# A change to a kernel

A Trainium2 kernel in raw Bass. Each change is traced through the code before it is run; then its result is given, and at the end why.

## The inputs

From the reference program:

~~~python
D_MODEL = 2048
BATCH = 1
SEQ = 256
DEPTH = 1
D_MIX = D_MODEL
NSA_HEADS = 8
NSA_KV_HEADS = 2
NSA_GROUP = NSA_HEADS // NSA_KV_HEADS
NSA_HEAD_DIM = 128
NSA_WIDTH = NSA_HEADS * NSA_HEAD_DIM
NSA_KV_WIDTH = NSA_KV_HEADS * NSA_HEAD_DIM
CMP_BLOCK = 32
CMP_STRIDE = 16
SLC_BLOCK = 64
SLC_TOP_N = 16
WINDOW = 512
SLC_QBLK = 64
WIN_QBLK = 128
RWKV_WIDTH = D_MIX - NSA_WIDTH
RWKV_HEAD_DIM = 64
RWKV_HEADS = RWKV_WIDTH // RWKV_HEAD_DIM
DECAY_LORA = 64
AAA_LORA = 64
SHIFT_COLS = 3 * RWKV_WIDTH + DECAY_LORA + AAA_LORA
NUM_BUCKETS = 32
MAX_DISTANCE = 1024
NORM_EPS = 1e-6
RWKV_GN_EPS = 64e-5
COL_Q = NSA_WIDTH
COL_KV = 6 * NSA_KV_WIDTH
COL_GATE = 3 * NSA_HEADS
COL_ZA = NSA_WIDTH
COL_ZB = RWKV_WIDTH
IN_COLS = COL_Q + COL_KV + COL_GATE + COL_ZA + SHIFT_COLS + COL_ZB
DEPTH_2 = 2
CHUNK = 64
Q_BLOCK = 128
N_MIXERS = 4
EPS = 1e-6
NEG_INF = -1e30
A_WIDTH = D_MODEL
A_HEADS = 16
A_HEAD_DIM = A_WIDTH // (2 * A_HEADS)
T5_BUCKETS = 32
T5_MAX_DIST = 128
B_HEADS = 4
def setup_inputs(seed=0):
    out = dict(first_inputs(seed))
    for name, value in second_inputs(seed + 1).items():
        if name != "x":
            out[name + "_2"] = value
    return out
def setup_inputs(seed=0):
    import zlib
    import numpy as np
    out = dict(_drawn_inputs(seed))
    spreads = {}
    factors = {'cmp_pos_k': 8.0,
     'rwkv_ln_b': 2.71,
     'a_qk_g_2': 5.78,
     'a_lambda_2': 5.82,
     'a_subln_g_2': 7.053,
     'b_gate_bias_2': 3.388,
     'b_out_g_2': 7.303}
    for name, (base, spread) in spreads.items():
        noise = np.random.default_rng([zlib.crc32(name.encode()), seed]).standard_normal(out[name].shape)
        drawn = base * np.exp(spread * noise) if base else spread * noise
        out[name] = __import__('jax').numpy.asarray(drawn.astype(out[name].dtype))
    for name, factor in factors.items():
        out[name] = (out[name] * factor).astype(out[name].dtype)
    return out
~~~

## The kernel

This version passes the check below. Parts that the changes do not touch are left out, as marked.

~~~python
import math
from contextlib import ExitStack
import numpy as np
import concourse.bass as bass
from concourse import mybir
F32 = mybir.dt.float32
F32R = mybir.dt.float32r
ACT = mybir.ActivationFunctionType
ALU = mybir.AluOpType
AX = mybir.AxisListType.X
P = 128
S = 256
NT = S // P
D = 2048
KT = D // P
PIECES = 4
HEAD, LATE = 4, 10
KP = KT // PIECES
NEG = -1e30
# ... lines 20 to 24 left out
T2_Q, T2_K, T2_G, T2_V = 0, 16, 32, 48
T3_Q, T3_K, T3_LR, T3_G, T3_V = 0, 8, 16, 32, 48
NCMP, OWN = 15, 7
CMP_BLOCK, CMP_STRIDE = 32, 16
NSA_H, DIFF_H = 8, 16
# ... lines 30 to 32 left out
K_ID, K_ONE, K_BLK, K_LOW, K_UP, K_UPI, K_LV1T, K_LV = 0, 128, 256, 384, 512, 640, 768, 896
# ... lines 34 to 50 left out
    for lv in range(5):
        b, j = 2 << lv, np.arange(LQ_W[lv])[None, :]
        col = j if lv < ODD else j // b * 2 * b + b + j % b
# ... lines 54 to 57 left out
    for tt in range(NT):
        end = np.arange(NCMP) * CMP_STRIDE + CMP_BLOCK - 1
# ... lines 60 to 62 left out
    return np.concatenate([np.asarray(c, np.float32) for c in cols], axis=1)
# ... lines 64 to 67 left out
    return np.concatenate([halves, whole], axis=1).astype(np.float32)
def half_sums(k, pe, n, rows, out, sq, first, last):
    at = K_WIN2 + 62 - 2 * n
# ... lines 71 to 85 left out
def view(ap, dims):
    return bass.AP(ap.tensor, ap.offset, [list(ap.ap[0])] + [list(d) for d in dims])
# ... lines 88 to 93 left out
def semaphores(nc, ctx, prefix, names):
    sems = [ctx.enter_context(nc.semaphore(f"{prefix}_{n}")) for n in names.split()]
    def clear():
        nums = sorted(s.num for s in sems)
        while nums:
            n = 1
            while n < len(nums) and nums[n] == nums[0] + n:
                n += 1
            nc.gpsimd.sem_clear(range(nums[0], nums[0] + n))
            nums = nums[n:]
    ctx.callback(clear)
    return sems
def sbuf(nc, ctx, name, shape, dt=F32):
    return ctx.enter_context(nc.sbuf_tensor(name, shape, dt))
RAW, RING, LEAD = 6, 4, 3
ODD = 2
CW = 256
# ... lines 111 to 128 left out
        kind, at, width = plan[c]
        k0, nk, c0, n = part(kind, width, q)
# ... lines 131 to 134 left out
def tiles(kind, col, n):
    return [(kind if WIDE else "T", (col + CW * j,), CW) for j in range(n)]
def one_tile(kind, col):
    return [(kind if WIDE else "T", (col,), P)]
def toks(col, n):
    if LONG:
        return [("V", (col + 2 * CW * j,), 2 * CW) for j in range(n // 2)]
    return [("tok", (col + CW * j,), CW) for j in range(n)]
class Gemm:
    def __init__(self, k, weights, plan, places, final, head=0):
        self.k, self.weights, self.following, self.head = k, weights, None, head
        self.chunks = [dict(kind=kind, width=width, dst=dst, after=after)
                       for (kind, _, width), (dst, after) in zip(plan, places, strict=True)]
        self.p0, self.c0 = k.pieces, k.chunks
# ... lines 149 to 155 left out
        self.starts, at = [], 0
        for c, _ in self.order:
# ... lines 158 to 160 left out
        self.units, self.sums, self.firsts, self.out = [], [], [], []
# ... lines 162 to 178 left out
    def end(self, c):
        return self.starts[self.last[c] + 1] if self.last[c] + 1 < self.n else self.slots
# ... lines 181 to 184 left out
        _, nk, _, n = part(self.chunks[c]["kind"], self.chunks[c]["width"], q)
        return nk * n
    def bank(self, c, u=0):
        return self.k.ps[:, c if 2 <= c < self.head else G_BANK + (self.units[c] + u) % 2, :]
    def free(self, pe, c, u=0):
        n = self.units[c] + u - 2
        if n >= 0 and not 2 <= c < self.head:
            pe.wait_ge(*self.k.released[n])
    def load(self, e, upto):
        k = self.k
        while self.loaded < min(upto, self.n):
            i = self.loaded
            p, m = self.p0 + i, self.elements(i)
            if p >= RAW:
                e.wait_ge(k.lo_made, p - RAW + 1)
            e.dma_start(k.raw[:, p % RAW, 0:m], self.weights[i, :, 0:m]).then_inc(k.raw_in[p % RAW], 16)
            self.loaded += 1
# ... lines 202 to 212 left out
    def piece(self, pe, i):
        k, p, (c, q) = self.k, self.p0 + i, self.order[i]
        spec = self.chunks[c]
        kind, w = spec["kind"], spec["width"]
        k0, nk, _, n = part(kind, w, q)
# ... lines 218 to 224 left out
        if kind == "V":
            for tt in range(NT):
                if q == 0 and tt:
                    self.free(pe, c, tt)
                ts, os = slice(tt * P, tt * P + P), self.bank(c, tt)
# ... lines 230 to 241 left out
        for kk in range(nk if kind != "V" else 0):
# ... lines 243 to 262 left out
            else:
                o = self.bank(c)
                for tt in range(NT):
# ... lines 266 to 268 left out
                    ts = slice(tt * P, tt * P + P)
# ... lines 270 to 274 left out
    def done(self, e, c, u=None):
        k, spec = self.k, self.chunks[c]
        if u == 0 and spec["kind"] == "V":
            e.wait_ge(k.tok_half, self.firsts[c] + 1)
        elif u is not None and spec["kind"] == "W":
            e.wait_ge(k.piece_used, self.p0 + self.first[c] + 2 * u + 2)
        else:
            e.wait_ge(k.piece_used, self.p0 + self.last[c] + 1)
    def pe(self, pe, first=0, upto=None):
        for i in range(first, self.n if upto is None else upto):
            yield from self.piece(pe, i)
    def act(self, act, evac, made=0, first=0, upto=None):
        return self.side(lambda g, i: g.hi(act, i), evac, made, first, upto)
    def dve(self, dve, evac, made=0, first=0, upto=None):
# ... lines 289 to 293 left out
        kind = self.chunks[c]["kind"]
# ... lines 295 to 297 left out
        elif i in self.last:
            evac(c, int(kind == "V"))
    def side(self, split, evac, made, first, upto):
        for i in range(first, self.n if upto is None else upto):
# ... lines 302 to 311 left out
            end = self.starts[i + 1] if i + 1 < self.n else self.slots
# ... lines 313 to 319 left out
def merged(slots, stages, at, s0=0):
    n = 0
    for s, _ in enumerate(slots, s0):
# ... lines 323 to 326 left out
def advance(steps, n):
    for _ in range(n):
        next(steps)
def drained(steps):
    for _ in steps:
        pass
def scaled_evac(k, g, dve, c, u):
    spec = g.chunks[c]
# ... lines 335 to 339 left out
    if spec["kind"] == "W":
        dst = spec["dst"][:, u, :]
# ... lines 342 to 349 left out
    k.nc.vector.tensor_tensor(spec["dst"], g.bank(c)[:, 0:nt * S].rearrange("p (j t) -> p j t", j=nt),
                              view(k.rsb[:, 0:1], [[0, nt], [1, S]]), ALU.mult).then_inc(k.evac_d, 1)
def token_evac(k, g, act, c, u):
    spec = g.chunks[c]
# ... lines 354 to 364 left out
def woven(slots, stages, at, s0=0):
    n = 0
    for s, _ in enumerate(slots, s0):
# ... lines 368 to 372 left out
NSA_A, NSA_WAIT = 5, 60
def nsa_slots(at):
    now = at[FINISHED] + NSA_WAIT
# ... lines 376 to 379 left out
    for _ in range(NSA_H):
# ... lines 381 to 383 left out
class SparseMixer:
# ... lines 385 to 394 left out
        self.sc = ar[:, 0:2304].rearrange("p (b r n) -> p b r n", b=3, r=2)
# ... lines 396 to 398 left out
        self.bias_a = ar[:, 8192:8192 + NSA_A * 3 * P].rearrange("p (h n) -> p h n", h=NSA_A)
        self.bias_b = room[:, 2304:2304 + (NSA_H - NSA_A) * 3 * P].rearrange("p (h n) -> p h n", h=NSA_H - NSA_A)
# ... lines 401 to 413 left out
    def table(self, h):
        return self.bias_a[:, h, :] if h < NSA_A else self.bias_b[:, h - NSA_A, :]
    def loads(self, sp, g, done):
# ... lines 417 to 425 left out
        parts_a = toeplitz_parts(k, sp, self.bias_a, 0, NSA_A, self.bi)
        parts_b = toeplitz_parts(k, sp, self.bias_b, NSA_A, NSA_H - NSA_A, self.bi)
# ... lines 428 to 432 left out
    def pe_stages(self, pe):
        k = self.k
        ident = k.con[:, K_ID:K_ID + P]
# ... lines 436 to 442 left out
        def turned(n):
            pe.wait_ge(self.hr, 2)
            pe.transpose(k.ps[:, 4 + n, 256:256 + 2 * NCMP], self.hidt[self.own[n], :],
                         ident[self.own[n], self.own[n]]).then_inc(self.hd, 1)
# ... lines 447 to 462 left out
        def turn(h):
            pe.wait_ge(self.nrm, 4 * h + 4)
            if h:
                pe.wait_ge(self.pte, h)
            for br in range(2):
                for b in range(3):
                    mm = pe.transpose(k.ps[:, 2 + br, b * P:(b + 1) * P],
                                      self.sc[:, h % 3, br, b * P:(b + 1) * P], ident)
            mm.then_inc(self.tpd, 1)
# ... lines 472 to 487 left out
        for tt in range(NT):
# ... lines 489 to 515 left out
        for tt in range(NT):
# ... lines 517 to 547 left out
    def act_stages(self, act):
        k, nc = self.k, self.k.nc
        def exps(h):
            act.wait_ge(self.nm2, 2 * h + 2)
            for br in range(2):
                for tt in range(NT):
                    rows = slice(P, 3 * P) if tt else slice(0, P)
# ... lines 555 to 567 left out
        for tt in range(NT):
# ... lines 569 to 624 left out
    def dve_stages(self, dve):
# ... lines 626 to 628 left out
        def before(h):
# ... lines 630 to 636 left out
            for tt in range(NT):
                rows = slice(P, 3 * P) if tt else slice(0, P)
                nc.vector.tensor_reduce(st[:, h, 0, :, tt], self.sc[:, h % 3, :, rows], AX, ALU.max,
                                        negate=True).then_inc(self.nm2, 1)
        def after(h):
# ... lines 642 to 647 left out
            for br in range(2):
                for tt in range(NT):
                    rows = slice(P, 3 * P) if tt else slice(0, P)
# ... lines 651 to 659 left out
        for n, (t, row) in enumerate(((T_KC, B_POSK), (T_VC, B_POSV))):
# ... lines 661 to 671 left out
        for tt, n in enumerate((OWN, NCMP)):
# ... lines 673 to 698 left out
        for tt in range(NT):
# ... lines 700 to 746 left out
def first_plan():
    def rows(base, hh):
        return tiles("W", C_ZA + (8 + base + 4 * hh) * P, 2)
    out = one_tile("T", C_ZA + 32 * P)
# ... lines 751 to 765 left out
def stage_slots(g):
    end = g.end
    at = [end(0) + 14, end(0) + 17, end(0) + 22]
    for hh in range(2):
        c = R_RVK + 6 * hh
        now = max(at[-1] + 2, end(c) + 2)
        at.append(now)
        waits = (end(c + 1), 0, 0, 0, end(c + 2), end(c + 3), 0, 0, 0, end(c + 4), 0, 0, 0, end(c + 5), 0, 0, 0)
        for after, gap in zip(waits, PREPARE_GAPS[hh]):
# ... lines 775 to 780 left out
        for _ in range(4):
# ... lines 782 to 786 left out
def first_layer(k, a, g, xt, following):
    nc = k.nc
    con = k.con
    ident, one, blk = (con[:, c:c + P] for c in (K_ID, K_ONE, K_BLK))
# ... lines 791 to 795 left out
    pre, va, vb = ar[0:16, 6936:7064], ar[0:81, 7064:7192], ar[0:B_END, 7192:7320]
# ... lines 797 to 802 left out
    rows = k.proj[:, 62:64, :].rearrange("p j t -> p (j t)")
# ... lines 804 to 828 left out
    def tok(t, ch, u, par):
        at = ch * 512 + u * P + 64 * par
# ... lines 831 to 865 left out
    def bank(par, y):
        return k.ps[:, 2 * par + y, :]
    def side_bank(par):
        return k.ps[:, 4 + par, :]
    at = stage_slots(g)
    late = nsa_slots(at)
    with ExitStack() as ctx:
# ... lines 873 to 880 left out
        tr, gd, tp, hi, lo, sq, ms, rt, rs, dg, bc, tr2, vec, rb, rbc = semaphores(
# ... lines 882 to 899 left out
        def spread_out(pe, done):
            for u in range(4):
                rows = slice(32 * u, 32 * u + 32)
# ... lines 903 to 1468 left out
        with nc.Block(no_gpsimd_drain=True) as block:
# ... lines 1470 to 1491 left out
            def _(pool):
                nc.gpsimd.memset(tn[32:33, :], NEG).then_inc(neg, 1)
                def load(dst, src, sem, n):
                    pool.dma_start(dst, src).then_inc(sem, 16)
                    n[0] += 16
                row = 0
                for nm, n in VA_ROWS[1:]:
                    src = a[nm][0]
                    src = src.rearrange("h d -> (h d)") if nm == "rwkv_r_k" else src
# ... lines 1501 to 1543 left out
            def _(pe):
# ... lines 1545 to 1555 left out
                pe.transpose(k.ps[:, 5, 0:16], pre, ident[0:16, 0:16]).then_inc(tr, 1)
                steps = chained(g.pe(pe), following.pe(pe, 0, PIECES))
                for kt in range(KT):
# ... lines 1559 to 1568 left out
                    mm.then_inc(tp, 1)
                merged(woven(steps, pe_stages(pe), at, 2 * KP), sparse.pe_stages(pe), late, 2 * KP)
            @block.scalar
            def _(act):
                act.wait_ge(gd, 1)
                nc.scalar.activation(warm, k.va[:, 0:1], ACT.Copy)
                for kt in range(KT):
                    act.wait_ge(tp, kt + 1)
# ... lines 1577 to 1588 left out
                steps = chained(g.act(act, lambda c, u: token_evac(k, g, act, c, u), RAW),
# ... lines 1590 to 1592 left out
            def _(dve):
# ... lines 1594 to 1606 left out
                nc.vector.tensor_scalar(st[:, 1, :], st[:, 0, :], 1.0 / D, EPS, ALU.mult, ALU.add).then_inc(ms, 1)
# ... lines 1608 to 1613 left out
                def evac(c, u):
                    if c == 0:
                        dve.wait_ge(bc, 1)
                        nc.vector.tensor_copy(k.rsb[:], k.ps[:, 0, 0:S]).then_inc(rs, 1)
                        dve.wait_ge(rs, 2)
                    scaled_evac(k, g, dve, c, u)
                steps = chained(g.dve(dve, evac, RAW), following.dve(dve, None, LEAD, 0, PIECES))
                merged(woven(steps, dve_stages(dve), at), sparse.dve_stages(dve), late)
def split_high(k, act, tiles, source, done):
    n = tiles.stop - tiles.start
    k.nc.scalar.activation(k.rounded[:, tiles, :], k.proj[:, source:source + n, :], ACT.Copy).then_inc(done, 1)
def split_low(k, dve, tiles, source, made, count, done):
    n = tiles.stop - tiles.start
    dve.wait_ge(made, count)
    k.nc.vector.tensor_tensor(k.rounded[:, source:source + n, :], k.proj[:, source:source + n, :],
                              k.rounded[:, tiles, :].bitcast(F32), ALU.subtract).then_inc(done, 1)
# ... lines 1630 to 1636 stand in the diff
    return (tiles("T", 0, HEAD) + tiles("W", HEAD * CW, 16 - HEAD) + toks(2 * D, 8) + tiles("W", 3 * D, 8))
def second_places(tile_rooms, tok_rooms):
    return tile_rooms(T2_Q, 16) + tok_rooms(T2_V, 16, 8) + tile_rooms(T2_G, 8)
QUADS = 4
def second_slots(g):
    end = g.end
    at = [g.starts[LATE] + 12]
    for m in range(QUADS):
        first = max(at[-1], end(2 * m + 1) + 2)
        at += [first, first + 7]
    at.append(end(7) + 16)
# ... lines 1648 to 1650 left out
    now = end(15) + 15
# ... lines 1652 to 1654 left out
    for _ in range(QUADS):
# ... lines 1656 to 1658 left out
    for _ in range(DIFF_H + 1):
# ... lines 1660 to 1662 left out
        now = max(now, end(D_G + n) + 2)
        at.append(now)
    return at + [now + 6]
def second_layer(k, a, g1, g2, g3, yg, xtok):
    nc = k.nc
    ident = k.con[:, K_ID:K_ID + P]
    one = k.con[:, K_ONE:K_ONE + P]
    xt = k.xt
    last = len(g1.chunks) - 1
    with ExitStack() as ctx:
        ar = k.arena
        sq = ar[:, 4096:5120].rearrange("p (n t) -> p n t", n=2)
        acc = ar[:, 5120:6144].rearrange("p (n t) -> p n t", n=2)
        rsy, ms = ar[:, 9984:10240], sbuf(nc, ctx, "t1_ms", [P, S])
        mst = sbuf(nc, ctx, "t1_mst", [P, NT])
        xin, sqd, acd, ssd, msd, rtd, rsd, tm, tp, xd, hd, ld, s2, a2, b2, m2, q2, r2 = semaphores(
# ... lines 1679 to 1685 stand in the diff
        ls = sbuf(nc, ctx, "df_ls", [P, 4])
        eps = sbuf(nc, ctx, "df_eps", [P, 1])
        sc = ar[:, 8448:9984].rearrange("p (a b n) -> p a b n", a=2, b=2)
        st = sbuf(nc, ctx, "df_st", [P, 2, 3, 2, NT])
# ... lines 1690 to 1697 left out
        (bi, bm, li, ch, sp2, rcd, l1, l2, l3, l4, sqd2, ssd2, rnd, rsd2, xn, sco, pre, nm2, exd, rc2, at1, att, tpd, pte, pvd, sqo, sso,
         epd, rto, od, sg, oo) = semaphores(
            nc, ctx, "df",
            "bi bm li ch sp2 rcd l1 l2 l3 l4 sqd ssd rnd rsd xn sco pre nm2 exd rc2 at1 att tpd pte pvd sqo sso epd rto od sg oo")
        rows = (slice(0, P), slice(P, 3 * P))
        at = second_slots(g2)
# ... lines 1704 to 1711 stand in the diff
            for u in range(4):
                mm = half_sums(k, pe, i, 32, k.ps[32 * u:32 * u + 32, f, 0:S], dsq4[:, u * S:(u + 1) * S],
                               i == 0, i == QUADS - 1)
            mm.then_inc(ssd2, 1)
        def spread(pe, m):
# ... lines 1717 to 1721 left out
            for u in range(4):
                rows = slice(32 * u, 32 * u + 32)
                mm = pe.matmul(k.ps[:, 2 + u, 0:S], chosen[rows, i * P:i * P + P], rnq[rows, :], start=True, stop=True)
            mm.then_inc(sp2, 1)
        def pe_stages(pe):
# ... lines 1727 to 1741 left out
                yield
            for i in range(DIFF_H + 1):
                h = i - 1
# ... lines 1745 to 1751 stand in the diff
                        o = k.ps[:, t, :]
                        pe.matmul(o[:, 0:P], q[:, 0:P], key[:, 0:P], start=True, stop=True)
                        mm = pe.matmul(o[:, P:3 * P], q[:, P:S], key, start=True, stop=True)
                    mm.then_inc(sco, 1)
                yield
                if i:
                    pe.wait_ge(att, 2 * h + 2)
                    for b in range(3):
                        mm = pe.transpose(k.ps[:, 2, b * P:(b + 1) * P], sc[:, h % 2, 0, b * P:(b + 1) * P], ident)
# ... lines 1761 to 1763 left out
                if i:
                    pe.wait_ge(pte, h + 1)
                    pe.wait_ge(k.evac_a, k.evacs[g2.c0 + D_V + h // V_HEADS + 1][0])
# ... lines 1767 to 1783 left out
        def act_stages(act):
# ... lines 1785 to 1787 left out
            for m in range(2 * QUADS):
                act.wait_ge(k.evac_d, k.evacs[g2.c0 + 2 * m + 2][1])
# ... lines 1790 to 1805 left out
            for i in range(DIFF_H + 1):
                h = i - 1
                yield
                if i:
                    act.wait_ge(tpd, h + 1)
                    nc.scalar.activation(pt, k.ps[:, 2, 0:3 * P], ACT.Copy).then_inc(pte, 1)
# ... lines 1812 to 1833 left out
            for n in range(8):
                act.wait_ge(k.evac_d, k.evacs[g2.c0 + D_G + n + 1][1])
# ... lines 1836 to 1844 left out
        def dve_stages(dve):
# ... lines 1846 to 1849 left out
            dve.wait_ge(li, 16)
            nc.vector.tensor_tensor(lp, lv4[:, 0:4:2, :], lv4[:, 1:4:2, :], ALU.mult).then_inc(l1, 1)
            dve.wait_ge(l1, 4)
            nc.vector.tensor_reduce(ls[:, 0:2], lp, AX, ALU.add).then_inc(l2, 1)
# ... lines 1854 to 1857 left out
            nc.vector.tensor_scalar(ls[:, 3:4], ls[:, 2:3], lam_init, None, ALU.add).then_inc(l4, 1)
            def roots(f):
# ... lines 1860 to 1862 left out
                nc.vector.tensor_scalar(rnq, k.ps[:, f, 0:S], 1.0 / 64, EPS, ALU.mult, ALU.add).then_inc(rnd, 1)
# ... lines 1864 to 1884 left out
                yield
            for i in range(DIFF_H + 1):
                h = i - 1
# ... lines 1888 to 1900 stand in the diff
                yield
                yield
                yield
                if i < DIFF_H:
                    s2_, st2 = sc[:, i % 2], st[:, i % 2]
# ... lines 1906 to 1910 left out
                    for tt in range(NT):
                        nc.vector.tensor_scalar(s2_[:, 1, rows[tt]], s2_[:, 1, rows[tt]], st2[:, 2, 1, tt:tt + 1], None,
# ... lines 1913 to 1927 left out
            for n in range(8):
                dve.wait_ge(sg, n + 1)
                dve.wait_ge(od, 2 * n + 2)
                z2 = k.proj[:, T2_G + 2 * n:T2_G + 2 * n + 2, :]
                nc.vector.tensor_tensor(z2, z2, k.proj[:, T2_Q + 2 * n:T2_Q + 2 * n + 2, :], ALU.mult).then_inc(oo, 1)
                if n:
                    split_low(k, dve, slice(2 * n - 2, 2 * n), T2_G + 2 * n - 2, k.o2_hi, n, k.o2_lo)
                yield
            split_low(k, dve, slice(14, 16), T2_G + 14, k.o2_hi, 8, k.o2_lo)
            yield
# ... lines 1938 to 1957 stand in the diff
                for c in range(last):
                    pool.wait_ge(sqd, c + 1)
                    if c == 0:
# ... lines 1961 to 1963 left out
                    nc.gpsimd.tensor_tensor(acc[:, 0], acc[:, 0], sq[:, c % 2], ALU.add).then_inc(acd, 1)
                for n in range(8):
# ... lines 1966 to 1970 left out
                    nc.gpsimd.tensor_tensor(acc[:, 1], acc[:, 1], sq[:, n % 2], ALU.add).then_inc(a2, 1)
                for u in range(4):
                    rows, at0 = slice(32 * u, 32 * u + 32), K_ID + 32 * u
                    if u:
                        pool.wait_ge(ch, u)
                    else:
# ... lines 1977 to 1987 stand in the diff
                    wide = g1.chunks[c]["kind"] == "W"
                    if wide and u == 0:
                        return
                    if wide:
                        act.wait_ge(k.tile_sum, g1.sums[c] + 2)
                        raw = yg[:, 2 * c:2 * c + 2, :].rearrange("p j t -> p (j t)")
                    else:
                        g1.done(act, c)
                        raw = g1.bank(c)
                    if c >= 2:
                        act.wait_ge(acd, c - 1)
                    nc.scalar.activation(sq[:, c % 2], raw, ACT.Square).then_inc(sqd, 1)
                    if wide:
                        act.wait_ge(sqd, c + 1)
                    for n in range(2):
                        j = 2 * c + n
                        m = nc.scalar.activation(yg[:, j, :], raw[:, n * S:(n + 1) * S], ACT.Copy,
                                                 scale=k.vb[:, B_POST + j:B_POST + j + 1])
                    m.then_inc(k.evac_a, 1)
                drained(g1.act(act, evac, PIECES + LEAD, PIECES))
                act.wait_ge(msd, 1)
                nc.scalar.activation(rsy[:], ms[:], ACT.Sqrt).then_inc(rtd, 1)
                steps = chained(g2.act(act, lambda c, u: token_evac(k, g2, act, c, u), LEAD),
# ... lines 2011 to 2018 left out
                for n in range(8):
                    act.wait_ge(xd, n + 1)
# ... lines 2021 to 2032 left out
            def _(dve):
                def evac(c, u):
                    if g1.chunks[c]["kind"] == "W":
                        g1.done(dve, c, u)
                        o = g1.bank(c, u)
                        nc.vector.tensor_reduce(yg[:, 2 * c + u, :], halves(o), AX, ALU.add).then_inc(k.tile_sum, 1)
                drained(g1.dve(dve, evac, PIECES + LEAD, PIECES))
                dve.wait_ge(ssd, 1)
                nc.vector.tensor_scalar(ms[:], k.ps[:, 5, 0:S], 1.0 / D, EPS, ALU.mult, ALU.add).then_inc(msd, 1)
# ... lines 2042 to 2044 left out
                steps = chained(g2.dve(dve, lambda c, u: scaled_evac(k, g2, dve, c, u), LEAD),
                                g3.dve(dve, None, LEAD, 0, PIECES))
                def scaled(n):
                    y2 = yg[:, 2 * n:2 * n + 2, :]
                    nc.vector.tensor_tensor(y2, y2, view(rsy[:, 0:1], [[0, 2], [1, S]]), ALU.mult).then_inc(tm, 1)
                def low(n):
                    for kt in (2 * n, 2 * n + 1):
                        dve.wait_ge(hd, kt + 1)
                        nc.vector.scalar_tensor_tensor(out=xt[:, kt, S:2 * S], in0=k.xT[:, kt, :],
# ... lines 2054 to 2066 stand in the diff
                    if n >= 2:
                        advance(steps, g2.starts[n - 1] - g2.starts[n - 2])
                advance(steps, late - g2.starts[6])
                norm_means(k, dve, b2, ms, mst, m2)
                norm_scales(k, dve, q2, r2)
                merged(steps, dve_stages(dve), at, late)
            @block.tensor
            def _(pe):
# ... lines 2075 to 2119 stand in the diff
def norm_sums(k, pe, acc, done):
    one = k.con[:, K_ONE:K_ONE + P]
    for h in range(2):
        pe.matmul(k.ps[:, 5, 0:S], one, acc[:, h * S:(h + 1) * S], start=(h == 0), stop=(h == 1))
    for tt in range(NT):
# ... lines 2125 to 2127 left out
    mm.then_inc(done, 1)
def norm_means(k, dve, summed, ms, mst, done):
    dve.wait_ge(summed, 1)
    k.nc.vector.tensor_scalar(ms[:], k.ps[:, 5, 0:S], 1.0 / D, EPS, ALU.mult, ALU.add)
    k.nc.vector.tensor_scalar(mst[:], k.ps[:, 4, 0:NT], 1.0 / D, EPS, ALU.mult, ALU.add).then_inc(done, 1)
def norm_roots(k, act, means, ms, mst, done):
    act.wait_ge(means, 1)
    k.nc.scalar.activation(k.rsb[:], ms[:], ACT.Sqrt)
    k.nc.scalar.activation(k.rst[:], mst[:], ACT.Sqrt).then_inc(done, 1)
def norm_scales(k, dve, roots, done):
    dve.wait_ge(roots, 1)
    k.nc.vector.reciprocal(k.rsb[:], k.rsb[:])
    k.nc.vector.reciprocal(k.rst[:], k.rst[:]).then_inc(done, 1)
    dve.wait_ge(done, 1)
def third_plan():
    return one_tile("T", 6160 - P) + tiles("W", 0, 8) + toks(2048, 8) + tiles("W", 4096, 8)
# ... lines 2144 to 2148 left out
def third_slots(g):
    end = g.end
    now = end(0) + 20
    at = [now]
# ... lines 2153 to 2156 left out
        now = max(now + gap, end(c) + 2)
        at.append(now)
    for h in range(GLA_H):
        now = max(now + 4, end(gla_values(h)) + 3)
# ... lines 2161 to 2163 left out
        now = max(now, end(GLA_G + n) + 2)
# ... lines 2165 to 2167 left out
def third_layer(k, a, g1, g2, g3):
# ... lines 2169 to 2172 left out
    H, DK, DV, CH = GLA_H, GLA_DK, GLA_DV, GLA_CHUNK
# ... lines 2174 to 2184 left out
    at = third_slots(g2)
    lead = g2.starts[PIECES + 1]
    with ExitStack() as ctx:
# ... lines 2188 to 2194 left out
        sc = ar[:, 8192:8192 + H * (S + P)].rearrange("p (h t) -> p h t", h=H)
        hd, ld, s2, a2, b2, m2, q2, r2, hf = semaphores(nc, ctx, "t2", "hd ld s2 a2 b2 m2 q2 r2 hf")
        (wz, wi, gz, zd, ab, ea, ln, mn, cs_, td, ce, ek, lz, ls, le, lf, kf, qf, scd, sce, out_d, sqo, sso, mso,
         rto, rso, y1, sg, y2) = semaphores(
            nc, ctx, "gl",
            "wz wi gz zd ab ea ln mn cs td ce ek lz ls le lf kf qf scd sce out sqo sso mso rto rso y1 sg y2")
        def pe_stages(pe):
            pe.wait_ge(wi, 16)
            pe.wait_ge(k.evac_d, k.evacs[g2.c0 + 1][1])
# ... lines 2204 to 2259 left out
        def dve_stages(dve):
# ... lines 2261 to 2316 left out
            def copies(h):
                dve.wait_ge(scd, h + 1)
                if h == 0:
                    dve.wait_ge(lz, 3)
                for rows, lo, hi in ((slice(0, 64), 0, S + P), (slice(64, P), CH, S), (slice(64, P), S + CH, S + P)):
                    nc.vector.tensor_copy(sc[rows, h, lo:hi], k.ps[rows, h % 2, lo:hi]).then_inc(sce, 1)
# ... lines 2323 to 2409 left out
        def added(e, c):
            if g1.chunks[c]["kind"] == "W":
                e.wait_ge(k.tile_sum, g1.sums[c] + 2)
            else:
                e.wait_ge(k.evac_d, k.evacs[g1.c0 + c + 1][1])
        with nc.Block(no_gpsimd_drain=True) as block:
# ... lines 2416 to 2423 left out
            def _(pool):
                nc.gpsimd.memset(wg, 0.0).then_inc(wz, 1)
                for n in range(8):
# ... lines 2427 to 2431 left out
                    nc.gpsimd.tensor_tensor(acc[:], acc[:], sq[:, n % 2], ALU.add).then_inc(a2, 1)
            @block.scalar
            def _(act):
# ... lines 2435 to 2444 left out
                def evac(c, u):
                    if c and not u:
                        high(c - 1)
                        square(c - 1)
                drained(g1.act(act, evac, PIECES + LEAD, PIECES))
                high(last)
                steps = chained(g2.act(act, lambda c, u: token_evac(k, g2, act, c, u), LEAD),
# ... lines 2452 to 2458 left out
            def _(dve):
# ... lines 2460 to 2466 left out
                def evac(c, u):
                    g1.done(dve, c, u)
                    if g1.chunks[c]["kind"] == "W":
                        xj, o = k.xT[:, 2 * c + u, :], g1.bank(c, u)
                        nc.vector.tensor_tensor(xj, o[:, 0:S], xj, ALU.add).then_inc(hf, 1)
                        dve.wait_ge(hf, g1.sums[c] - g1.sums[0] + u + 1)
                        nc.vector.tensor_tensor(xj, o[:, S:2 * S], xj, ALU.add).then_inc(k.tile_sum, 1)
                    else:
                        x2 = k.xT[:, 2 * c:2 * c + 2, :]
                        nc.vector.tensor_tensor(x2, g1.bank(c).rearrange("p (j t) -> p j t", j=2), x2,
                                                ALU.add).then_inc(k.evac_d, 1)
                    if c and not u:
                        low(c - 1)
                drained(g1.dve(dve, evac, PIECES + LEAD, PIECES))
                low(last)
                steps = chained(g2.dve(dve, lambda c, u: scaled_evac(k, g2, dve, c, u), LEAD),
# ... lines 2483 to 2488 left out
            def _(pe):
# ... lines 2490 to 2492 left out
                g2.reads(ready, lambda kt: xt[:, kt, 0:S], lambda kt: xt[:, kt, S:2 * S])
# ... lines 2494 to 2498 left out
                drained(g1.pe(pe, PIECES))
                steps = chained(g2.pe(pe), g3.pe(pe, 0, PIECES))
                advance(steps, lead)
                pe.wait_ge(a2, 8)
                norm_sums(k, pe, acc, b2)
                merged(steps, pe_stages(pe), at, lead)
# ... lines 2505 to 2583 stand in the diff
    drained(toeplitz_parts(k, e, dst, h0, heads, sem))
def toeplitz_parts(k, e, dst, h0, heads, sem):
    row = k.rows_dram.shape[1] * 384
    for p0 in range(0, P, SKEW):
        at = k.rows_dram.offset + h0 * 384 + P - 1 - p0
        src = bass.AP(k.rows_dram.tensor, at, [[row - 1, SKEW], [384, heads], [1, S]])
# ... lines 2590 to 2595 stand in the diff
    n = 2 * CMP_BLOCK * 2 * NCMP
    return (room[:, 0:n].rearrange("p (n l b) -> p n l b", n=2, l=CMP_BLOCK),
            room[0:32 + 2 * NCMP, 2048:2048 + P])
def program(nc, a, out):
    k = Kernel()
    k.nc = nc
    k.chunks = k.pieces = k.sums = k.firsts = 0
    k.evacs, k.released = [(0, 0)], []
    with ExitStack() as ctx:
        k.raw = sbuf(nc, ctx, "w_raw", [P, RAW, PIECE])
        base = -(-nc.sbuf_base // 32) * 32
        k.proj = sbuf(nc, ctx, "proj", [P, 64, S])
        k.rounded = nc.alloc_sbuf_tensor_at("proj_rounded", [P, 64, S], F32R, offset=base)
        k.con = sbuf(nc, ctx, "con", [P, K_END])
# ... lines 2610 to 2613 left out
        k.ps = ctx.enter_context(nc.psum_tensor("ps", [P, 8, 512], F32))
        k.rows_dram = nc.dram_tensor("bias_rows_dram", [SKEW, NSA_H + DIFF_H, 384], F32, kind="Internal").ap()
        k.rows_out, k.w1_in, k.hi_made, k.lo_made, k.piece_used, k.evac_a, k.evac_d = (
            ctx.enter_context(nc.semaphore(n)) for n in
            ("rows_out", "w1_in", "hi_made", "lo_made", "piece_used", "evac_a", "evac_d"))
        k.tile_sum, k.tok_first, k.tok_half = (
            ctx.enter_context(nc.semaphore(n)) for n in ("tile_sum", "tok_first", "tok_half"))
        k.va_in, k.vb_in, k.tab_in, k.half_done = (
            ctx.enter_context(nc.semaphore(n)) for n in ("va_in", "vb_in", "tab_in", "half_done"))
        k.raw_in = [ctx.enter_context(nc.semaphore(f"raw_in{i}")) for i in range(RAW)]
        k.o1_hi, k.o1_lo, k.o1_yhi, k.o1_ylo, k.o2_hi, k.o2_lo, k.o3_hi, k.o3_lo = (
            ctx.enter_context(nc.semaphore(n)) for n in ("o1_hi", "o1_lo", "o1_yhi", "o1_ylo", "o2_hi", "o2_lo", "o3_hi", "o3_lo"))
# ... lines 2626 to 2628 left out
        k.arena = sbuf(nc, ctx, "arena", [P, 10240])
        k.xT = k.arena[:, 0:KT * S].rearrange("p (j t) -> p j t", j=KT)
        def tile_rooms(t0, n, after=None):
# ... lines 2632 to 2638 left out
        def by_kind(c):
            return "act" if c["kind"] in ("tok", "V") else "dve"
        in1 = Gemm(k, a["w_in"], first_plan(), first_places(k, tile_rooms, one_room, tok_rooms), by_kind)
        out1 = Gemm(k, a["w_out"], out_plan(), tile_rooms(T_Y, 8), lambda c: "act")
        in2 = Gemm(k, a["a_w_in_2"], second_plan(), second_places(tile_rooms, tok_rooms), by_kind, HEAD)
        out2 = Gemm(k, a["a_w_out_2"], out_plan(), tile_rooms(T_Y, 8), lambda c: None if c["kind"] == "W" else "dve")
        in3 = Gemm(k, a["b_w_in_2"], third_plan(), third_places(tile_rooms, one_room, tok_rooms), by_kind)
        out3 = Gemm(k, a["b_w_out_2"], last_plan(), [(None, None)] * len(last_plan()), lambda c: "dve")
        for g, then in zip((in1, out1, in2, out2, in3), (out1, in2, out2, in3, out3)):
            g.following = then
        first_layer(k, a, in1, k.xt, out1)
# ... lines 2650 to 2656 stand in the diff
        "a_w_in_2", "a_qk_g_2", "a_lambda_2", "a_subln_g_2", "a_w_out_2", "b_w_in_2", "b_w_gate_2",
        "b_gate_bias_2", "b_out_g_2", "b_w_out_2"]
def kernel(**inputs):
    import concourse.bacc as bacc
    from concourse.bass_utils import run_bass_kernel_spmd
    nc = bacc.Bacc("TRN2", target_bir_lowering=False, num_devices=1)
    arrays, args = {}, {}
    given = {n: inputs[n] for n in _INS}
    for name, plan, head in (("w_in", first_plan(), 0), ("w_out", out_plan(), 0), ("a_w_in_2", second_plan(), HEAD),
# ... lines 2666 to 2677 stand in the diff
~~~

## The check

Each version is built for the chip and then run in the instruction-level simulator with its race detector on. The run must end, and the outputs must be finite and agree with the reference within bounds. A version can fail by a data race, a semaphore race, a deadlock, NaN or inf, wrong values, a read of memory that it has not written, or a refusal by the build. The simulator fills memory that was never written with NaN and refuses most reads of bytes that still belong to an earlier tile.

## Change 1, to the kernel above

~~~diff
--- before.py
+++ after.py
@@ -1630,7 +1630,7 @@
 OUT1_HIGH = (slice(0, 4), slice(4, 8), slice(8, 12), slice(44, 48))
 def first_high(kt):
     return OUT1_HIGH[kt // 4].start + kt % 4
-DIFF_A = 10
+DIFF_A = 7
 D_V, V_HEADS = 16, 4 if LONG else 2
 D_G = D_V + DIFF_H // V_HEADS
 def second_plan():
@@ -1679,7 +1679,7 @@
             nc, ctx, "t1", "xin sqd acd ssd msd rtd rsd tm tp xd hd ld s2 a2 b2 m2 q2 r2")
         v = k.proj[:, T2_V:T2_V + 16, :].rearrange("p j t -> p (j t)").rearrange("p (t n) -> p t n", t=NT)
         lam_init = 0.8 - 0.6 * math.exp(0.0)
-        bias_a = k.proj[:, T2_G:T2_G + 15, :].rearrange("p j t -> p (j t)").rearrange("p (h n) -> p h n", h=DIFF_A)
+        bias_a = k.proj[:, T2_G:T2_G + DIFF_A, :]
         lv = k.proj[:, T2_G + 15, :]
         bias_b = ar[:, 6144:8448].rearrange("p (h n) -> p h n", h=DIFF_H - DIFF_A)
         gq, gs = sbuf(nc, ctx, "df_gq", [P, 2]), sbuf(nc, ctx, "df_gs", [P, 1])
@@ -1704,8 +1704,6 @@
         late = g2.starts[LATE]
         def table(h):
             return bias_a[:, h, :] if h < DIFF_A else bias_b[:, h - DIFF_A, :]
-        def turned(n):
-            return g2.bank(0) if n == 0 else k.ps[:, (0, 2, 3, 0, 1, 4, 0, 1)[n], :]
         def sums(pe, m):
             f, i = m // QUADS, m % QUADS
             pe.wait_ge(sqd2, m + 1)
@@ -1745,7 +1743,7 @@
                 if i < DIFF_H:
                     pe.wait_ge(xn, 2 * QUADS)
                     if i:
-                        pe.wait_ge(pre, i)
+                        pe.wait_ge(pre, 2 * i)
                     for t in range(2):
                         ps_ = slice(64 * t, 64 * t + 64)
                         q, key = k.proj[ps_, T2_Q + i, :], k.proj[ps_, T2_K + i, :]
@@ -1888,13 +1886,15 @@
                 if i < DIFF_H:
                     dve.wait_ge(sco, i + 1)
                     if i == 0:
-                        dve.wait_ge(bm, 4)
+                        dve.wait_ge(bm, 2)
                     if i >= 2:
                         dve.wait_ge(tpd, i - 1)
-                    nc.vector.tensor_tensor(sc[:, i % 2], k.ps[:, 0:2, 0:3 * P],
-                                            view(table(i)[:, 0:1], [[0, 2], [1, 3 * P]]), ALU.add).then_inc(pre, 1)
-                    dve.wait_ge(pre, i + 1)
                     for tt in range(NT):
+                        nc.vector.tensor_tensor(sc[:, i % 2, :, rows[tt]], k.ps[:, 0:2, rows[tt]],
+                                                view(table(i)[:, P - P * tt:P - P * tt + 1], [[0, 2], [1, P + P * tt]]),
+                                                ALU.add).then_inc(pre, 1)
+                    for tt in range(NT):
+                        dve.wait_ge(pre, 2 * i + tt + 1)
                         nc.vector.tensor_reduce(st[:, i % 2, 0, :, tt], sc[:, i % 2, :, rows[tt]], AX, ALU.max,
                                                 negate=True).then_inc(nm2, 1)
                 yield
@@ -1938,20 +1938,18 @@
         with nc.Block(no_gpsimd_drain=True) as block:
             @block.sync
             def _(sp):
-                sp.dma_start(xtok, a["x"][0].rearrange("(t p) n -> p t n", p=P)).then_inc(xin, 16)
+                sp.dma_start(k.xT[:], a["x_turned"]).then_inc(xin, 16)
+                sp.dma_start(lv[:], a["a_lambda_2"][0].rearrange("a b -> (a b)").partition_broadcast(P)).then_inc(li, 16)
+                parts_a = skewed_parts(k, sp, bias_a, NSA_H, DIFF_A, bi)
+                parts_b = skewed_parts(k, sp, bias_b, NSA_H + DIFF_A, DIFF_H - DIFF_A, bi)
+                for c in range(P // SKEW):
+                    g1.load(sp, PIECES + RAW + 2 * c + 3)
+                    next(parts_a)
+                    g1.load(sp, PIECES + RAW + 2 * c + 4)
+                    next(parts_b)
                 g1.load(sp, g1.n)
-                g2.load(sp, RAW + LEAD - 1)
-                sp.wait_ge(tp, 8)
-                sp.dma_start(lv[:], a["a_lambda_2"][0].rearrange("a b -> (a b)").partition_broadcast(P)).then_inc(li, 16)
-                parts_a = toeplitz_parts(k, sp, bias_a, NSA_H, DIFF_A, bi)
-                parts_b = toeplitz_parts(k, sp, bias_b[:], NSA_H + DIFF_A, DIFF_H - DIFF_A, bi)
-                for c in range(P // SKEW):
-                    next(parts_a)
-                    g2.load(sp, RAW + PIECES * (2 * c + 1))
-                    next(parts_b)
-                    g2.load(sp, RAW + PIECES * (2 * c + 2))
                 g2.load(sp, g2.n)
-                sp.wait_ge(bi, 2 * SKEW_DONE)
+                sp.wait_ge(bi, 16 * 2 * (P // SKEW))
                 g3.load(sp, PIECES + RAW)
             @block.gpsimd
             def _(pool):
@@ -1977,11 +1975,10 @@
                         pool.wait_ge(a2, 8)
                     nc.gpsimd.tensor_copy(chosen[rows, :].rearrange("p (a b) -> p a b", a=2 * QUADS),
                                           view(k.con[rows, at0:at0 + 1], [[1, 2 * QUADS], [0, 64]])).then_inc(ch, 1)
-                pool.wait_ge(bi, 2 * SKEW_DONE)
-                for part in (bias_a, bias_b[:]):
-                    nc.gpsimd.memset(part[0:64, :, 64:P], NEG).then_inc(bm, 1)
-                    nc.gpsimd.memset(part[0:64, :, 5 * 64:3 * P], NEG).then_inc(bm, 1)
-                pool.wait_ge(bm, 4)
+                pool.wait_ge(bi, 16 * 2 * (P // SKEW))
+                for part in (bias_a, bias_b):
+                    nc.gpsimd.memset(part[0:64, :, 3 * 64:S], NEG).then_inc(bm, 1)
+                pool.wait_ge(bm, 2)
             @block.scalar
             def _(act):
                 def evac(c, u):
@@ -2054,13 +2051,12 @@
                                                        scalar=k.vb[:, B_N0 + kt:B_N0 + kt + 1],
                                                        in1=xt[:, kt, 0:S].bitcast(F32),
                                                        op0=ALU.mult, op1=ALU.subtract).then_inc(ld, 1)
+                dve.wait_ge(xin, 16)
                 scaled(0)
                 for n in range(8):
                     dve.wait_ge(tm, n + 1)
-                    dve.wait_ge(tp, n + 1)
-                    nc.vector.tensor_tensor(k.xT[:, 2 * n:2 * n + 2, :],
-                                            turned(n).rearrange("p (j t) -> p j t", j=2),
-                                            yg[:, 2 * n:2 * n + 2, :], ALU.add).then_inc(xd, 1)
+                    x2 = k.xT[:, 2 * n:2 * n + 2, :]
+                    nc.vector.tensor_tensor(x2, x2, yg[:, 2 * n:2 * n + 2, :], ALU.add).then_inc(xd, 1)
                     if n < 7:
                         scaled(n + 1)
                     low(n)
@@ -2075,45 +2071,24 @@
                 def ready(pe, c, kt):
                     if c == 0:
                         pe.wait_ge(ld, kt + 1)
-                    elif c < HEAD and kt == 0 and c >= 2:
-                        pe.wait_ge(xd, c)
                 g2.reads(ready, lambda kt: xt[:, kt, 0:S], lambda kt: xt[:, kt, S:2 * S])
                 def ready_out(pe, c, kt):
                     if c == 0 and kt % 2 == 0:
                         pe.wait_ge(k.o2_lo, kt // 2 + 1)
                 g3.reads(ready_out, lambda kt: k.rounded[:, T2_Q + kt, :],
                          lambda kt: k.rounded[:, T2_G + kt, :])
-                def turn(n):
-                    if n == 0:
-                        pe.wait_ge(xin, 16)
-                        g2.free(pe, 0)
-                    if n >= 6:
-                        pe.wait_ge(xd, n - 2)
-                    for u in range(2):
-                        for tt in range(NT):
-                            kt = 2 * n + u
-                            mm = pe.transpose(turned(n)[:, u * S + tt * P:u * S + (tt + 1) * P],
-                                              xtok[:, tt, kt * P:(kt + 1) * P], ident)
-                    mm.then_inc(tp, 1)
                 steps = g1.pe(pe, PIECES)
                 advance(steps, g1.starts[g1.n - 1] - g1.starts[PIECES])
                 pe.wait_ge(acd, last)
                 for h in range(2):
                     pe.matmul(k.ps[:, 5, 0:S], one, acc[:, 0, h * S:(h + 1) * S], start=(h == 0), stop=False)
                 drained(steps)
-                turn(0)
                 pe.wait_ge(sqd, last + 1)
                 for h in range(2):
                     mm = pe.matmul(k.ps[:, 5, 0:S], one, sq[:, last % 2, h * S:(h + 1) * S], start=False, stop=(h == 1))
                 mm.then_inc(ssd, 1)
-                for n in range(1, 6):
-                    turn(n)
                 steps = chained(g2.pe(pe), g3.pe(pe, 0, PIECES))
-                advance(steps, g2.starts[4])
-                turn(6)
-                advance(steps, g2.starts[5] - g2.starts[4])
-                turn(7)
-                advance(steps, late - g2.starts[5])
+                advance(steps, late)
                 pe.wait_ge(a2, 8)
                 norm_sums(k, pe, acc[:, 1], b2)
                 merged(steps, pe_stages(pe), at, late)
@@ -2505,79 +2480,38 @@
 def out_plan():
     return tiles("T", 0, 1) + tiles("W", CW, 7)
 def last_plan():
-    return [("tok", (0,), CW)] + toks(CW, 6) + [("tok", (7 * CW,), CW)]
+    return tiles("T", 0, 7) + one_tile("T", 7 * CW) + one_tile("T", 7 * CW + P)
 def last_projection(k, g, out):
     nc = k.nc
-    ident = k.con[:, K_ID:K_ID + P]
-    xtok = k.arena[:, 4096:8192].rearrange("p (t n) -> p t n", t=NT)
-    parts, at = [], 0
-    for c, spec in enumerate(g.chunks):
-        if spec["kind"] == "V":
-            parts += [(c, tt, slice(tt, tt + 1), at, 2 * CW) for tt in range(NT)]
-        else:
-            parts.append((c, 0, slice(0, NT), at, CW))
-        at += spec["width"]
-    turns = (1, 3, 5) if len(g.chunks) == 8 else (1, 2, 3)
-    stage = k.arena[:, 8192:9216].rearrange("p (b n) -> p b n", b=2)
+    rooms, at = [], 0
+    for spec in g.chunks:
+        rooms.append(slice(at, at + spec["width"] // P))
+        at += spec["width"] // P
     with ExitStack() as ctx:
-        tp, tc, st0, st1 = semaphores(nc, ctx, "t3", "tp tc st0 st1")
-        stored = (st0, st1)
+        stored, = semaphores(nc, ctx, "t3", "stored")
         with nc.Block(no_gpsimd_drain=True) as block:
             @block.sync
             def _(sp):
-                for n, (c, tt, ts, col, w) in enumerate(parts):
+                for c, js in enumerate(rooms):
                     g.load(sp, g.last[c] + 3 + RAW)
-                    sp.wait_ge(*k.released[g.units[c] + tt])
-                    o = out.rearrange("(t p) n -> p t n", p=P)[:, ts, col:col + w]
-                    sp.dma_start(o, stage[:, n % 2].rearrange("p (t n) -> p t n", n=w)).then_inc(stored[n % 2], 16)
-                for par in range(2):
-                    sp.wait_ge(stored[par], 16 * len(parts[par::2]))
+                    sp.wait_ge(k.evac_d, k.evacs[g.c0 + c + 1][1])
+                    sp.dma_start(out[:, js, :], k.xT[:, js, :]).then_inc(stored, 16)
+                sp.wait_ge(stored, 16 * len(rooms))
             @block.scalar
             def _(act):
-                def copies(q):
-                    for tt in range(NT):
-                        n = 2 * q + tt
-                        act.wait_ge(tp, n + 1)
-                        nc.scalar.activation(xtok[:, tt, q * 512:(q + 1) * 512], k.ps[:, n % 6, :],
-                                             ACT.Copy).then_inc(tc, 1)
-                def evac(c, u):
-                    if c in turns and (g.chunks[c]["kind"] != "V" or u):
-                        copies(turns.index(c) + 1)
-                copies(0)
-                drained(g.act(act, evac, PIECES + LEAD, PIECES))
+                drained(g.act(act, lambda c, u: None, PIECES + LEAD, PIECES))
             @block.vector
             def _(dve):
                 def evac(c, u):
-                    n = next(i for i, x in enumerate(parts) if x[0] == c and (x[1] == u or g.chunks[c]["kind"] != "V"))
-                    _, _, ts, col, w = parts[n]
-                    g.done(dve, c, u)
-                    dve.wait_ge(tc, 2 * ((col + w - 1) // 512) + 2)
-                    if n >= 2:
-                        dve.wait_ge(stored[n % 2], 16 * (n // 2))
-                    nc.vector.tensor_tensor(stage[:, n % 2].rearrange("p (t n) -> p t n", n=w),
-                                            g.bank(c, u).rearrange("p (t n) -> p t n", n=w),
-                                            xtok[:, ts, col:col + w],
-                                            ALU.add).then_inc(k.evac_d if u or w == CW else k.tok_first, 1)
+                    x2 = k.xT[:, rooms[c], :]
+                    n = rooms[c].stop - rooms[c].start
+                    g.done(dve, c)
+                    nc.vector.tensor_tensor(x2, g.bank(c)[:, 0:n * S].rearrange("p (j t) -> p j t", j=n), x2,
+                                            ALU.add).then_inc(k.evac_d, 1)
                 drained(g.dve(dve, evac, PIECES + LEAD, PIECES))
             @block.tensor
             def _(pe):
-                def turn(q):
-                    for tt in range(NT):
-                        n = 2 * q + tt
-                        if n >= 6:
-                            pe.wait_ge(tc, n - 5)
-                        for u in range(4):
-                            mm = pe.transpose(k.ps[:, n % 6, u * P:(u + 1) * P], k.xT[:, 4 * q + u, tt * P:(tt + 1) * P],
-                                              ident)
-                        mm.then_inc(tp, 1)
-                steps = g.pe(pe, PIECES)
-                turn(0)
-                now = g.starts[PIECES]
-                for q, c in enumerate(turns, 1):
-                    advance(steps, g.end(c) - now)
-                    now = g.end(c)
-                    turn(q)
-                drained(steps)
+                drained(g.pe(pe, PIECES))
 SKEW = 16
 SKEW_DONE = 16 * 2 * (P // SKEW)
 def toeplitz(k, e, dst, h0, heads, sem):
@@ -2590,6 +2524,13 @@
         own = bass.AP(k.rows_dram.tensor, at + P, [[row - 1, SKEW], [384, heads], [1, P]])
         e.dma_start(dst[p0:p0 + SKEW, :, P:3 * P], src).then_inc(sem, 16)
         e.dma_start(dst[p0:p0 + SKEW, :, 0:P], own).then_inc(sem, 16)
+        yield
+def skewed_parts(k, e, dst, h0, heads, sem):
+    row = k.rows_dram.shape[1] * 384
+    for p0 in range(0, P, SKEW):
+        at = k.rows_dram.offset + h0 * 384 + P - 1 - p0
+        src = bass.AP(k.rows_dram.tensor, at, [[row - 1, SKEW], [384, heads], [1, S]])
+        e.dma_start(dst[p0:p0 + SKEW, :, :], src).then_inc(sem, 16)
         yield
 def compression_rooms(k):
     room = k.proj[:, T_FEAT + 8:T_FEAT + 24, :].rearrange("p j t -> p (j t)")
@@ -2650,7 +2591,7 @@
         xtok = k.proj[:, T_FEAT + 8:T_FEAT + 24, :].rearrange("p j t -> p (j t)").rearrange("p (t n) -> p t n", t=NT)
         second_layer(k, a, out1, in2, out2, k.proj[:, T_Y:T_Y + 16, :], xtok)
         third_layer(k, a, out2, in3, out3)
-        last_projection(k, out3, out[0])
+        last_projection(k, out3, out)
 _INS = ["x", "pre_norm_g", "w_in", "rel_bias_table", "cmp_pos_k", "cmp_pos_v", "cmp_k_w1", "cmp_k_w2",
         "cmp_v_w1", "cmp_v_w2", "rwkv_mu", "rwkv_w0", "rwkv_w2", "rwkv_a0", "rwkv_a2", "rwkv_k_k",
         "rwkv_k_a", "rwkv_r_k", "rwkv_ln_w", "rwkv_ln_b", "w_out", "post_norm_g", "norm_g_2", "rel_bias_2",
@@ -2666,12 +2607,13 @@
                              ("a_w_out_2", out_plan(), 0), ("b_w_in_2", third_plan(), 0),
                              ("b_w_out_2", last_plan(), 0)):
         given[name] = arranged(np.asarray(inputs[name])[0], plan, head)
+    given["x_turned"] = np.asarray(inputs["x"])[0].T.reshape(KT, P, S).transpose(1, 0, 2)
     given["constants"], given["buckets"], given["selectors"] = constants(), bucket_tables(), selectors()
     for name, value in given.items():
         v = np.ascontiguousarray(value)
         arrays[f"in_{name}"] = v
         args[name] = nc.dram_tensor(f"in_{name}", v.shape, mybir.dt.from_np(v.dtype), kind="ExternalInput").ap()
-    out = nc.dram_tensor("out_0", (1, S, D), F32, kind="ExternalOutput").ap()
+    out = nc.dram_tensor("out_0", (P, KT, S), F32, kind="ExternalOutput").ap()
     program(nc, args, out)
     r = run_bass_kernel_spmd(nc, [arrays], core_ids=[0])
-    return r.results[0]["out_0"]
+    return np.ascontiguousarray(np.asarray(r.results[0]["out_0"]).transpose(2, 1, 0)).reshape(1, S, D)
~~~

### Trace

1. The diff, in its order:
 - `DIFF_A` 10 to 7.
 - `bias_a` becomes proj tiles 32..38; `lv` stays tile 47; `bias_b` keeps arena 6144:8448 and now holds 9 heads.
 - `turned` is removed.
 - PE waits `pre` at 2*i instead of i.
 - DVE makes two bias adds per head, with `bm` 2 and `pre` counted by two.
 - Sync loads `x_turned` into `k.xT`, then `lv`, then the 16 bias parts between `g1.load` calls. The wait on `tp` is gone, and the `bi` target is `16 * 2 * (P // SKEW)`.
 - GpSimd makes two memsets instead of four.
 - DVE waits `xin` and adds into `k.xT` in place.
 - PE loses every `turn`, with the `tp` increments and the `xd` waits.
 - The last projection uses T chunks, stores from `k.xT`, and drops `stage`, `xtok` and the banks for transposes.
 - `skewed_parts` is new.
 - The output and `x_turned` have shape [P, KT, S]; the host turns them.

2. Table sizes. `bias_a` is [P, 7, 256]. `bias_b` has 2304 / 9 = 256 elements per head, so `rearrange` divides. The destination of `skewed_parts`, `dst[p0:p0 + SKEW, :, :]`, is [16, heads, 256], and its source is [16][heads][256]. Shapes agree for 7 and for 9 heads, and 7 + 9 = 16.

3. Table contents. The old layout held `own` (source offset +128) in columns 0:128 and `src` in 128:384. The new one holds only `src`, in 0:256. For tt=0 the view starts at `P - 0` = 128 with length 128, which is `src` at +128, the old `own`. For tt=1 it starts at 0 with length 256. Both match. The old masks 64:128 and 320:384 on partitions 0:64 both fall on `src` columns 192:256, and `3 * 64:S` is that range. The question of a lost mask is closed.

4. Counts. There are 8 parts for each table, 16 DMAs of 16, so `bi` reaches 256, and both waits ask for 256. Every DMA must be complete at the full sum. `bm` gets one increment for each of two tables, and DVE waits 2. For head 0 the adds bring `pre` to 1 and 2; the reduces wait 1 and 2. For head 7 they bring it to 15 and 16; PE before head 8 waits 16. For head 15 the last values are 31 and 32. PE therefore overwrites banks 0 and 1 only after both adds of the previous head. Each add has one PSUM input and one SBUF input, output shape [P, 2, 128] or [P, 2, 256], which is legal for VectorE.

5. Residual input. `k.xT` is arena 0:4096. In this layer `sq` begins at 4096, so the load does not overlap `sq`, `acc`, `bias_b`, `sc` or `rsy`. DVE has `dve.wait_ge(xin, 16)` before the first in-place add. `x_turned[p, kt, t]` is x[t, kt*128+p], which is the layout the old transposes made. With `turn` gone, the `xd` waits for banks 2 and 3 guard nothing, because `turned` was what occupied those banks. That closes.

6. When does Sync write `lv` and the tables? Before the change, `sp.wait_ge(tp, 8)` stood before `sp.dma_start(lv[:], ...)`. The eighth `tp` came from `turn(7)`, which PE issues after `drained(steps)` of g1. The wait ordered the write after all of g1's matmuls as well as after the transposes. Now the queue issues `k.xT` and then `lv` at once, with no wait between the block's start and the write.

7. Who else owns tile 47? `lv = k.proj[:, T2_G + 15, :]` with T2_G = 32 is tile 47, 256 floats, exactly filled by the 4 by 64 lambda row broadcast over 128 partitions. `k.rounded` is placed with `alloc_sbuf_tensor_at(..., offset=base)`, where `base` is the aligned `nc.sbuf_base` taken just before `k.proj` is allocated, so rounded tile 47 and proj tile 47 are the same bytes. `split_low` confirms the in-place use: it reads `k.proj[:, source]` and writes `k.rounded[:, source]`.

8. Is rounded tile 47 live then? `OUT1_HIGH = (slice(0, 4), slice(4, 8), slice(8, 12), slice(44, 48))`, and `first_high(15)` = 44 + 3 = 47. This is the high part of out1's operand for contraction tile 15. The `reads` call that installs it for out1 is among lines left out, but the name and the printed table give its place. g1 of `second_layer` is out1: `second_layer(k, a, out1, in2, out2, ...)`.

9. PE's use by hand. `first_layer` runs `following.pe(pe, 0, PIECES)`, four pieces. `second_layer` starts with `steps = g1.pe(pe, PIECES)`, continuing at piece 4. `out_plan` has eight chunks contracted over KT = 16, in pieces of KP = 4. In a middle chunk and in the last chunk alike, the piece with q=3 needs contraction tiles 12..15, hence rounded 44..47. Reads of tile 47 go on until `drained(steps)`.

10. Can any wait order these reads before the DMA? The first wait Sync can meet is inside `g1.load`, after `lv` has been issued, and `lo_made` there concerns the weight ring. `li` is only awaited by DVE before it uses lambda. PE waits on nothing from `li`. The `k.xT` load ahead on the queue does not order it either: the Trainium skill's DMA page says completion is not FIFO per issuing engine, and in any case that load knows nothing of PE. So the DMA write of tile 47 and PE's reads of it are unordered. The write may also land before the reads, which would put lambda values in the out1 product.

11. The bias parts. Tiles 32..38 are not in `OUT1_HIGH`. Whether they hold out1's low parts depends on places that are left out (`T_FEAT` and the first layer's sources), so nothing is claimed there. `bias_b` at arena 6144:8448 has no printed user in g1.

12. Last projection. The widths are 7*256 + 128 + 128 = 2048, so `rooms` gives seven pairs, then tile 14 and tile 15. The evac adds `g.bank(c)[:, 0:n * S]` into `k.xT`, and Sync waits `k.evac_d` at that chunk's count before storing. Nine stores give 144, matching `16 * len(rooms)`. `x2` is not written again after its store. The host transpose (2, 1, 0) gives [S, KT, P], reshaped to (1, S, D), which is right.

13. Weighing. The arithmetic of the new tables, counts and output holds. The fault is the unguarded early write of `lv` into tile 47 while out1 still reads its high part there. It exists on every schedule, since no semaphore links the two. Wrong values could follow, but with the race detector on, the unordered pair should be reported first. The forecast is a data race in SBUF.

Verdict before the run: it fails with a data race (chance of passing: 8 in 100).

### Result

The version failed with a data race.

~~~text
RaceCondition: Single-core race (core 0)
READ(proj_rounded_49) without proper synchronization with prior op WRITE(proj) that updates df_li to 16, but this READ only waited on df_li >= 0. The prior op is SDMA packets on HWDGE queue of SP (qSPDynamicHW) engines 0,1,2,3,4,5,6,7,8,9,10,11,12,13,14,15 (#185 on engine 0).
Prior Instruction I-7545 :  SP DMACopy out=[dt.float32@proj_set+12032:[[16384, 128], [1, 256]]] in=[dt.float32@in_a_lambda_2_set:[[0, 128], [1, 256]]] queue=qSPDynamicHW mode=Copy oob_is_err=True cce_op=AluOpType.bypass single_packet=False ant_dge_precooked=True  update:S[df_li]+=16
Current Instruction I-9777 :  PE Matmult out=[dt.float32@ps_set+3584:[[4096, 128], [1, 256]]] in=[dt.float32r@proj_rounded_49_set+12032:[[16384, 128], [1, 256]], dt.float32r@w_hi_set+3840:[[4096, 128], [1, 128]]] start_tensor_calc=False stop_tensor_calc=False tile_size=(128, 128) tile_position=(0, 0) 
~~~

## Trying a fix

Step 10 of the trace found this fault. WRITE(proj) I-7545, raising `df_li` to 16, is the `lv` load; READ(proj_rounded_49) I-9777 is an out1 matmul on PE. Offset 12032 is 47 * 256, tile 47 in both. `ssd` can order the write after every such read.

~~~diff
--- before.py
+++ after.py
@@ -1940,5 +1940,4 @@
             def _(sp):
                 sp.dma_start(k.xT[:], a["x_turned"]).then_inc(xin, 16)
-                sp.dma_start(lv[:], a["a_lambda_2"][0].rearrange("a b -> (a b)").partition_broadcast(P)).then_inc(li, 16)
                 parts_a = skewed_parts(k, sp, bias_a, NSA_H, DIFF_A, bi)
                 parts_b = skewed_parts(k, sp, bias_b, NSA_H + DIFF_A, DIFF_H - DIFF_A, bi)
@@ -1949,4 +1948,7 @@
                     next(parts_b)
                 g1.load(sp, g1.n)
+                g2.load(sp, RAW + LEAD - 1)
+                sp.wait_ge(ssd, 1)
+                sp.dma_start(lv[:], a["a_lambda_2"][0].rearrange("a b -> (a b)").partition_broadcast(P)).then_inc(li, 16)
                 g2.load(sp, g2.n)
                 sp.wait_ge(bi, 16 * 2 * (P // SKEW))
~~~

PE raises `ssd` on a matmul issued after `drained(steps)`, so the write of tile 47 follows every out1 read. Loading `RAW + LEAD - 1` pieces of g2 first, as before the change, keeps the splitters fed and should avoid a deadlock. `li` still reaches 16. The risk left is `bias_a` in tiles 32 to 38, still written early: left-out places decide whether out1's low parts lie there. A pass is more likely than not. Chance of passing: 72 in 100.

The patched version passed the check.

The run confirms that waiting on `ssd` closes the race without a deadlock, and it reports none on the early `bias_a` parts; the patched version was not run on a chip. The patch cures the fault. It gives up the early `lv` load, and g2 loads past the first 8 pieces now wait for `ssd`, which also follows the norm sums. A wait on `k.piece_used` for g1's last piece would be narrower; no run tested it.

## Why change 1 failed

The deciding rule is in the code and the message: a DMA write and a PE read of the same bytes need a semaphore between them, in one direction or the other. Before the change `sp.wait_ge(tp, 8)` supplied it, since `turn(7)` comes after `drained(steps)` of g1. A chip could be harmed: engines and DMA run unsynchronised, so lambda values can replace the activations before PE reads them. No run on a chip was made.

The trace in hindsight. Steps 6 to 8 and 10 decided it.

Step 9 rested on the left-out `part` and `WIDE`. Its "the piece with q=3 needs contraction tiles 12..15", claimed for a middle and the last chunk alike, is not settled by the printed lines. It does not fit the printed `done` if those chunks are kind "W", where `2 * u + 2` finishes a unit after two pieces, so 16 tiles make eight a piece; if `WIDE` is false they are kind "T" and this objection falls away. Tile 47 is read either way.

Step 11 left the bias tables open. The patched version still loads them between the `g1.load` calls, into tiles 32 to 38 and the arena, and the checker finds no race there.

To carry over. When a change removes a wait ahead of a DMA into reused SBUF, list every reader and writer of those bytes under each aliased name, here the float32r view, and find what still orders each access and the DMA's write.
